# A change to a kernel

A Trainium2 kernel in raw Bass. Each change is traced through the code before it is run; then its result is given, and at the end why.

## The inputs

From the reference program:

~~~python
D_MODEL = 1024
BATCH = 1
SEQ = 512
DEPTH = 2
N_MIXERS = 2
N_A_LAYERS = (DEPTH + 1) // 2
N_B_LAYERS = DEPTH // 2
DIL_CONFIGS = ((128, 1), (512, 4), (2048, 16))
N_GROUPS = len(DIL_CONFIGS)
A_HEADS = 8
A_HEAD_DIM = 128
A_WIDTH = A_HEADS * A_HEAD_DIM
A_QKV_COLS = 3 * N_GROUPS * A_WIDTH
B_HEADS = 8
Q_LORA = 256
KV_LORA = 128
NOPE_DIM = 128
ROPE_DIM = 64
V_DIM = 128
QK_DIM = NOPE_DIM + ROPE_DIM
B_IN_COLS = Q_LORA + KV_LORA + ROPE_DIM
D_FF = 4 * D_MODEL
ROPE_THETA = 10000.0
EPS = 1e-6
Q_BLOCK = 128
NEG_FILL = -1e30
POOL_WINDOWS = (2, 4, 8, 16)
N_POOL_GROUPS = 4
POOL_GROUP_DIM = D_MODEL // 16
POOL_WIDTH = N_POOL_GROUPS * POOL_GROUP_DIM
HEAD_DIM = 64
N_Q_HEADS = D_MODEL // 128
N_KV_HEADS = 2
GROUP = N_Q_HEADS // N_KV_HEADS
Q_WIDTH = N_Q_HEADS * HEAD_DIM
KV_WIDTH = N_KV_HEADS * HEAD_DIM
WINDOW = 128
ROT_DIM = HEAD_DIM // 4
ROPE_THETA_2 = 500000.0
CONV_WIDTH = D_MODEL // 4
CONV_K = 3
N_BRANCHES = 3
FFN_K = 3
ALPHA = (2 * DEPTH) ** 0.25
def setup_inputs(seed=0):
    out = dict(first_inputs(seed))
    for name, value in second_inputs(seed + 1).items():
        if name != "x":
            out[name + "_2"] = value
    return out
def setup_inputs(seed=0):
    import zlib
    import numpy as np
    out = dict(_drawn_inputs(seed))
    spreads = {}
    factors = {'a_q_gain': 6.308,
     'a_k_gain': 5.762,
     'b_q_a_gain': 8.0,
     'b_kv_a_gain': 2.864,
     'b_q_gain': 8.0,
     'b_k_gain': 8.0,
     'pool_scale_2': 2.824,
     'attn_sinks_2': 59.568}
    for name, (base, spread) in spreads.items():
        noise = np.random.default_rng([zlib.crc32(name.encode()), seed]).standard_normal(out[name].shape)
        drawn = base * np.exp(spread * noise) if base else spread * noise
        out[name] = __import__('jax').numpy.asarray(drawn.astype(out[name].dtype))
    for name, factor in factors.items():
        out[name] = (out[name] * factor).astype(out[name].dtype)
    return out
~~~

## The kernel

This version passes the check below. Parts that the changes do not touch are left out, as marked.

~~~python
from contextlib import ExitStack, contextmanager
import numpy as np
import concourse.bass as bass
from concourse import mybir
F32 = mybir.dt.float32
F32R = mybir.dt.float32r
BF16 = mybir.dt.bfloat16
I32 = mybir.dt.int32
ALU = mybir.AluOpType
ACT = mybir.ActivationFunctionType
AX_X = mybir.AxisListType.X
P = 128
S = 512
D = 1024
KT = D // P
# ... lines 16 to 18 left out
NHF = 3
NSQ = 4
# ... lines 21 to 24 left out
UP_SETS = D_FF2 // P // 2
DEPTH2 = 2
# ... lines 27 to 40 left out
L_POOL, L_CONV, L_LN1G, L_LN1B, L_LN2G, L_LN2B, L_SINK = 0, 2, 8, 16, 24, 32, 40
# ... lines 42 to 44 left out
N_LALL = N_LPAR + 2 * P
A_PAIRS2 = dict(slab=36, group=26, sq=24, qk=24, att=16)
FFN_QUARTER = dict(slab=16, group=4, split=8)
# ... lines 48 to 50 left out
H_LAYER = dict(slab=120, group=58, split=4 + 8 + 8 + 2 * UP_SETS + 8, att=16, hl=1, sq=16, ln=2, ts=2, up=UP_SETS)
# ... lines 52 to 60 left out
    def value(self, k=0):
        v = self.n + k
        for per, i in self.terms:
            v = i * per + v
        return v
# ... lines 66 to 71 left out
class Counts:
    NAMES = ("slab", "group", "split", "sq", "qk", "att", "ts", "mp", "hl", "ln", "up")
    def __init__(self):
        self.at = {name: Pos(0) for name in self.NAMES}
    def take(self, name, k=1):
        at = self.at[name]
        self.at[name] = at + k
        return at
    @contextmanager
    def stage(self, **adds):
        start = dict(self.at)
        yield
        for name in self.NAMES:
            went = self.at[name].n - start[name].n
            assert went in (0, adds.get(name, 0)), (name, went, adds)
            self.at[name] = start[name] + adds.get(name, 0)
    @contextmanager
    def loop(self, eng, runs, adds):
        start = dict(self.at)
        with eng.Fori(0, runs) as i:
            for name in self.NAMES:
                self.at[name] = start[name].inside(adds.get(name, 0), i)
            with self.stage(**adds):
                yield i
        for name in self.NAMES:
            self.at[name] = start[name] + runs * adds.get(name, 0)
# ... lines 98 to 102 left out
def add_waits(eng, sem, pos, k=0):
    if pos.terms or pos.n + k > 0:
        eng.wait_ge(sem, pos.value(k))
def block_program(nc, n_slabs, x_in, weights, consts, tables, masks_a, gains, table_h, layer_in, posn, out):
    with ExitStack() as ctx:
        def sb(name, shape, dt=F32):
            return ctx.enter_context(nc.sbuf_tensor(name, shape, dt))
        def sem(name):
            return ctx.enter_context(nc.semaphore(name))
        XT = sb("XT", [P, KT, S])
        HH = sb("HH", [P, KT, S], F32R)
        HL = sb("HL", [P, KT, S], F32R)
# ... lines 115 to 121 left out
        lpar = sb("lpar", [P, N_LALL])
        col = sb("col", [P, 32])
        arena = sb("arena", [P, 42 * S])
        def tiles(at, n=1):
# ... lines 126 to 133 left out
        sq = tiles3(7, NSQ)
# ... lines 135 to 163 left out
        hfH = tiles3(13, NHF)
# ... lines 165 to 168 left out
        sqH = tiles3(20, 4)
# ... lines 170 to 174 left out
        smH = tiles3(36, 2)
        pTH = tiles3(38, 2)
        muH, rsH = tiles(36), tiles(37)
# ... lines 178 to 184 stand in the diff
        acc_free = [sem("acc_free0"), sem("acc_free1")]
        split_src, split_hi, split_done = sem("split_src"), sem("split_hi"), sem("split_done")
        sq_ready, sq_used = sem("sq_ready"), sem("sq_used")
        ts_ready = sem("ts_ready")
        rs_ready, qk_done = sem("rs_ready"), sem("qk_done")
        att_s, att_m, att_e, att_n = sem("att_s"), sem("att_m"), sem("att_e"), sem("att_n")
        att_t, att_c, att_o, att_h = sem("att_t"), sem("att_c"), sem("att_o"), sem("att_h")
        lat_sq, lat_sum, lat_rs = sem("lat_sq"), sem("lat_sum"), sem("lat_rs")
        mp_sq, mp_sum, mp_rs, mp_done = sem("mp_sq"), sem("mp_sum"), sem("mp_rs"), sem("mp_done")
        ang_ready, trig_ready = sem("ang_ready"), sem("trig_ready")
        pool_ready, mix_done = sem("pool_ready"), sem("mix_done")
        rot_done, qh_done = sem("rot_done"), sem("qh_done")
        h_ready = sem("h_ready")
        ln_mean, ln_x = sem("ln_mean"), sem("ln_x")
        dve_held, pe_held = sem("dve_held"), sem("pe_held")
        y_ready, silu_ready = sem("y_ready"), sem("silu_ready")
        block = ctx.enter_context(nc.Block())
        def held(eng, sem):
            eng.sem_inc(sem, 1)
# ... lines 204 to 210 left out
        def wait_taken(eng, g, parts=FREE):
            eng.wait_ge(acc_free[g.mod(2)], g.div(2).times(FREE).value(FREE + parts))
        def wait_used(eng, slab):
            eng.wait_ge(w_used, slab.value(1 + SLOTS))
        @block.sync
# ... lines 216 to 224 stand in the diff
            sp.dma_start(mask_a, masks_a).then_inc(table_load, 16)
            with sp.Fori(1, n_slabs // SLOTS) as i:
                for n in range(SLOTS):
                    sp.wait_ge(w_lo, i * SLOTS + (n + 1 - SLOTS))
                    sp.dma_start(raw[:, n, :], weights[i * SLOTS + n]).then_inc(w_load[n], 16)
# ... lines 230 to 236 stand in the diff
        def _(pool):
            def low_part(n, slab):
                pool.wait_ge(w_hi, slab)
                nc.gpsimd.tensor_tensor(wl[:, n, :], raw[:, n, :], wh[:, n, :], ALU.subtract).then_inc(w_lo, 1)
# ... lines 241 to 246 left out
        def _(act):
# ... lines 248 to 251 left out
            def high_parts(first, k):
                for j in range(k):
                    s = first + j
# ... lines 255 to 257 left out
                    act_f(wh[:, n, :], raw[:, n, :], ACT.Copy).then_inc(w_hi, 1)
            def set_of(nslab, between=None, at=0):
                g, s = c.take("group"), c.take("slab", nslab)
                if between is not None:
                    high_parts(s + SLOTS, at)
                    between()
                    high_parts(s + (SLOTS + at), nslab - at)
                else:
                    high_parts(s + SLOTS, nslab)
                return g, s + (nslab - 1)
# ... lines 268 to 285 stand in the diff
                    act.drain()
                    act_f(rs[:, 0, :], rs[:, 0, :], ACT.Exp, scale=-0.5).then_inc(ts_ready, 1)
                    s = c.take("split", KT)
                    for t in range(KT):
                        write_high(HH[:, t, :], hf[:, t % NHF, :], s + t)
            def attend(steps, width, sm_b, pT_b, scale, exps, out_at):
                a = c.take("att", steps)
                g = c.take("group", steps)
                def e(j):
                    exps(j, a + j)
                def copy(j):
                    w = width(j)
                    act.wait_ge(att_t, (a + j).value(1))
                    act_f(pT_b[:, j % 2, 0:w], flat(g + j, 2 * S, w), ACT.Copy).then_inc(att_c, 1)
                def high(j):
                    act.wait_ge(att_o, (a + j).value(1))
                    act_f(out_at(j), flat(g + j, 3 * S + 256, P), ACT.Copy).then_inc(att_h, 1)
# ... lines 303 to 309 left out
            def a_copy_square(tset, between=None):
                g, last = set_of(4, between, 2)
                wait_used(act, last)
                n = c.take("sq", 4)
                for t in range(4):
# ... lines 315 to 317 left out
                    act_f(sq[:, (n + t).mod(NSQ), :], bank(g, t), ACT.Square).then_inc(sq_ready, 1)
                return g, n
            def a_rms(g, n, q):
                for t in range(4):
                    act.wait_ge(sq_used, (n + t).value(1))
                    act.wait_ge(qk_done, (q + t).value(1))
                    act_f(rs[:, t, :], bank(g, t), ACT.Ln, scale=1.0 / P, bias=cst[:, C_EPS6:C_EPS6 + 1])\
# ... lines 325 to 328 left out
            def a_pair(pair):
# ... lines 330 to 333 left out
                g, last = set_of(4, lambda: a_rms(g2, n2, q + 8), 2)
                wait_used(act, last)
                act_f(vA[:, :, :], ps[:, 4 * g.mod(2):4 * g.mod(2) + 4, :], ACT.Copy).then_inc(acc_free[g.mod(2)], FREE)
                g, last = set_of(2)
                wait_used(act, last)
# ... lines 339 to 346 stand in the diff
                        s = c.take("split", 4)
                        base = 4 * _
                        for t in range(5):
                            if t < 4:
                                if t >= 2:
                                    act.wait_ge(split_src, (s + t).value(-1))
                                else:
                                    add_waits(act, split_src, s, 0)
                                act_f(relu[:, t % 2, :], bank(g, t), ACT.Relu).then_inc(acc_free[g.mod(2)], 1)
# ... lines 356 to 362 stand in the diff
                wait_taken(eng, g + (-2))
# ... lines 364 to 379 stand in the diff
                act_f(lat[:, t, :], bank(g, t), ACT.Copy)
                op = act_f(msq[:, t, :], bank(g, t), ACT.Square)
            op.then_inc(lat_sq, 1)
            act.wait_ge(lat_sum, 1)
            act_f(rs[:, 0, :], bank(g, 0), ACT.Ln, scale=1.0 / 256, bias=cst[:, C_EPS6:C_EPS6 + 1])
            act_f(rs[:, 1, :], bank(g, 1), ACT.Ln, scale=1.0 / 128, bias=cst[:, C_EPS6:C_EPS6 + 1])\
# ... lines 386 to 389 left out
            s = c.take("split", 3)
            for t in range(3):
                write_high(HH[:, t, :], hf[:, t, :], s + t)
            def m_rms(g, first, m2):
                act.wait_ge(mp_sum, m2)
                for t in range(2):
                    op = act_f(rs[:, first + t, :], bank(g, t), ACT.Ln, scale=1.0 / 192,
                               bias=cst[:, C_EPS6:C_EPS6 + 1])
                    op.then_inc(acc_free[g.mod(2)], 2)
                act.drain()
                for t in range(2):
                    act_f(rs[:, first + t, :], rs[:, first + t, :], ACT.Exp, scale=-0.5).then_inc(mp_rs, 1)
            with c.loop(act, 2, M_PAIRS2) as i:
                log_and_exp()
                for half in range(2):
                    m = c.take("mp")
                    gq, last = set_of(1)
                    wait_used(act, last)
                    add_waits(act, lat_rs, Pos(2))
                    for t in range(3):
                        act_f(qm[:, t, :], bank(gq, t), ACT.Copy)
                        op = act_f(msq2[:, t, :], bank(gq, t), ACT.Square)
                    op.then_inc(mp_sq, 1)
                    gk, last = set_of(1)
                    wait_used(act, last)
                    for t in range(2):
                        act_f(kn[:, t, :], bank(gk, t), ACT.Copy)
                        act_f(msq3[:, t, :], bank(gk, t), ACT.Square)
                    act_f(vM[:, :, :], ps[:, 4 * gk.mod(2) + 2:4 * gk.mod(2) + 4, :].rearrange(
                        "p b (t s) -> p (b t) s", s=256), ACT.Copy).then_inc(mp_sq, 1)
                    m_rms(gq, 0, m.times(2).value(1))
                    m_rms(gk, 2, m.times(2).value(2))
                    base = c.at["group"]
                    attend(8, lambda j: S, sm, pT, B_SCALE,
# ... lines 424 to 442 stand in the diff
                act.wait_ge(ln_mean, ln.value(1))
# ... lines 444 to 450 stand in the diff
                act.drain()
                act_f(rsH, rsH, ACT.Exp, scale=-0.5).then_inc(ts_ready, 1)
# ... lines 453 to 459 stand in the diff
                    g, last = set_of(4)
                    wait_used(act, last)
                    s = c.take("split", 2)
                    yb = 4 * (k % 2)
                    for t in range(4):
                        tap = L_TAPS + 2 * 4 * UP_SETS + first + 4 * k + t if isinstance(first, int) else \
                            first + (L_TAPS + 2 * 4 * UP_SETS + 4 * k + t)
                        act_f(ycv[:, yb + t, :], bank(g, t), ACT.Identity, scale=lpar[:, bass.ds(tap, 1)])\
                            .then_inc(y_ready, 1)
                    for t in range(2):
                        wait_taken(act, g, t + 1)
                        act_f(silu[:, t, :], ycv[:, yb + t, :], ACT.Silu).then_inc(silu_ready, 1)
                    for t in range(2):
                        write_high(MH[:, 2 * k + t, :], hfH[:, t, :], s + t)
                set_of(sets)
                set_of(sets)
            with c.loop(act, DEPTH2, H_LAYER) as layer:
                hl = c.take("hl")
                act.wait_ge(h_ready, hl.value(1))
                act.dma_start(lpar[:, :], layer_in[layer]).then_inc(layer_load, 16)
                g, last = set_of(4)
                wait_used(act, last)
                for dst, t in ((u[:, 0, 16:UP], 0), (u[:, 1, 16:UP], 1), (xc[:, 0, :], 2), (xc[:, 1, :], 3)):
                    act_f(dst, bank(g, t), ACT.Copy).then_inc(acc_free[g.mod(2)], 1)
                g, last = set_of(4)
                wait_used(act, last)
                for dst, t in ((gb[:, 0, :], 0), (gb[:, 1, :], 1), (gc[:, 0, :], 2), (gc[:, 1, :], 3)):
                    act_f(dst, bank(g, t), ACT.Copy).then_inc(acc_free[g.mod(2)], 1)
                g, last = set_of(4)
                wait_used(act, last)
                for t in range(4):
                    act_f(qh[:, t, :], bank(g, t), ACT.Copy).then_inc(acc_free[g.mod(2)], 1)
                g, last = set_of(2)
                wait_used(act, last)
                act_f(qh[:, 4, :], bank(g, 0), ACT.Copy).then_inc(acc_free[g.mod(2)], 1)
                vps = bank(g, 1).rearrange("p (t s) -> p t s", s=P)
                act_f(vzH[:, 0, :, 0:64], vps[:, :, 0:64], ACT.Copy).then_inc(acc_free[g.mod(2)], 1)
                act_f(vzH[:, 1, :, 64:P], vps[:, :, 64:P], ACT.Copy).then_inc(acc_free[g.mod(2)], 2)
# ... lines 498 to 510 left out
                def exp_heads(j, a):
# ... lines 512 to 515 left out
                    for h in range(2):
                        op = act_f(smH[:, j % 2, h * w:(h + 1) * w], smH[:, j % 2, h * w:(h + 1) * w], ACT.Exp,
                                   scale=H_SCALE, bias=col[:, b + 16 + h:b + 17 + h],
# ... lines 519 to 522 left out
                with c.loop(act, 2, H_GATES):
                    for b, k in enumerate((1, 2, 1)):
                        before = c.at["group"] + (-1)
                        g, last = set_of(4)
                        wait_used(act, last)
                        wait_taken(act, before)
                        for t in range(4):
                            act_f(sg[:, t, :], bank(g, t), ACT.Sigmoid).then_inc(acc_free[g.mod(2)], 1)
                        set_of(k)
                s = c.take("split", KT)
                for t in range(KT):
# ... lines 534 to 544 stand in the diff
            mm = nc.tensor.matmul
            def slab_set(nslab, per_slab, body, between=None):
                g, s = c.take("group"), c.take("slab", nslab)
                wait_set_free(pe, g)
                for j in range(nslab):
                    pe.wait_ge(w_lo, (s + j).value(1))
                    slot = (s + j).mod(SLOTS)
                    for k in range(per_slab):
                        last = body(g, slot, k, j * per_slab + k)
                    last.then_inc(w_used, 1)
                    if between is not None and j == 1:
                        between()
                return g
            def features(nslab, xh, xl, ready, first=0, n_tiles=4, width=512, per_slab=2, between=None):
                n_k = nslab * per_slab
                def body(g, slot, k, kt):
                    ready(kt)
                    for t in range(n_tiles):
                        at = k * width + t * P
                        for w, x in ((wh, xh), (wh, xl), (wl, xh)):
                            op = mm(bank(g, t), w[:, slot, at:at + P], x[:, first + kt, :],
                                    start=(kt == 0 and w is wh and x is xh), stop=(kt == n_k - 1 and w is wl))
                    return op
                return slab_set(nslab, per_slab, body, between)
# ... lines 569 to 577 left out
            def split_ready(s):
                return lambda kt: pe.wait_ge(split_done, (s + kt).value(1))
            nothing = lambda kt: None
# ... lines 581 to 586 left out
            def norm():
                with c.stage(group=1, sq=8, ts=1, split=8):
                    g = c.take("group")
                    wait_set_free(pe, g)
                    sum_squares(g, ones, sq, None)
                    return c.take("split", KT)
# ... lines 593 to 619 left out
            def wait_last_groups():
                g = c.at["group"]
                wait_taken(pe, g + (-1))
                wait_taken(pe, g + (-2))
            def a_sums(g, n):
                for t in range(4):
                    pe.wait_ge(sq_ready, (n + t).value(1))
                    mm(bank(g, t), ones, sq[:, (n + t).mod(NSQ), :], start=True, stop=True).then_inc(sq_used, 1)
            def a_pair(ready):
# ... lines 629 to 634 left out
                def first():
# ... lines 636 to 651 left out
            def ffn(s1):
                with c.loop(pe, 4, FFN_QUARTER):
                    s = c.take("split", 8)
                    features(4, HH, HL, split_ready(s1))
                    features(4, HH, HL, nothing)
                    features(4, MH, ML, split_ready(s))
                    features(4, MH, ML, nothing)
            pe.sem_inc(w_used, SLOTS)
            pe.wait_ge(const_load, 32)
            s1 = norm()
# ... lines 662 to 670 left out
            s1 = norm()
# ... lines 672 to 676 left out
            s1 = c.take("split", 3)
            for t in range(3):
                split_ready(s1)(t)
            with c.loop(pe, 2, M_PAIRS2):
                for _ in range(2):
                    m = c.take("mp")
                    gq = features(1, HH, HL, nothing, n_tiles=3, width=384)
                    def body(g, slot, k, kt):
# ... lines 685 to 688 left out
                        for t in range(4):
                            for w, x in ((wh, HH), (wl, HH), (wh, HL)):
                                op = mm(bank(g, 2 + t // 2)[:, (t % 2) * 256:(t % 2 + 1) * 256],
                                        x[:, 2, t * P:(t + 1) * P], w[:, slot, 256:512],
                                        start=(t % 2 == 0 and w is wh and x is HH),
                                        stop=(t % 2 == 1 and x is HL), skip_group_check=True)
# ... lines 695 to 706 left out
                    def scores(j, g):
                        h, r = j // 4, slice((j % 4) * P, (j % 4 + 1) * P)
                        mm(flat(g, 0, S), qm[:, h, r], kn[:, h, :], start=True, stop=False)
                        return mm(flat(g, 0, S), qm[:, 2, r], kz[:, h, :], start=False, stop=True)
                    attend(8, scores, lambda j: 4, lambda j, b: vM[:, b, (j // 4) * P:(j // 4 + 1) * P], sm, pT,
                           lambda: pe.wait_ge(mp_done, m.value(1)))
            wait_last_groups()
# ... lines 714 to 729 stand in the diff
                wait_set_free(pe, g)
                sum_squares(g, mean_w, sqH, None)
                return c.take("split", KT)
            def up_part(sets, ready):
                s = c.at["split"]
                for k in range(sets):
                    features(4, HH, HL, ready)
                    c.take("split", 2)
                    c.take("up")
                features(sets, MH, ML, split_ready(s))
# ... lines 740 to 746 stand in the diff
                    for w, x in ((wh, HH), (wh, HL), (wl, HH)):
                        mm(bank(g, 0), w[:, slot, k * 256:k * 256 + P], x[:, kt, :],
                           start=(kt == 0 and w is wh and x is HH), stop=(kt == KT - 1 and w is wl))
                    for t in range(4):
                        for w, x in ((wh, HH), (wl, HH), (wh, HL)):
                            op = mm(bank(g, 1)[:, t * P:(t + 1) * P], x[:, kt, t * P:(t + 1) * P],
                                    w[:, slot, k * 256 + P:(k + 1) * 256],
                                    start=(kt == 0 and t == 0 and w is wh and x is HH),
                                    stop=(kt == KT - 1 and x is HL), skip_group_check=True)
                    return op
                gkv = slab_set(2, 4, kv)
                g = c.take("group")
                wait_set_free(pe, g)
                pe.wait_ge(layer_load, hl.times(16).value(16))
                for t in range(2):
                    pe.wait_ge(pool_ready, hl.times(2).value(t + 1))
                    mm(bank(g, t), lpar[:, L_MIX + t * P:L_MIX + (t + 1) * P], pooled[:, t, :], start=True, stop=True)\
                        .then_inc(mix_done, 1)
                s4 = c.take("split", 4)
                g = c.take("group")
# ... lines 767 to 774 left out
                def scores(j, g):
                    t, n = j // 4, j % 4
                    keys = slice(0, P) if n == 0 else slice((n - 1) * P, (n + 1) * P)
# ... lines 778 to 787 left out
                pe.wait_ge(split_done, s4.value(4))
                held(pe, pe_held)
                with c.loop(pe, 2, H_GATES):
                    for k, first in ((1, 0), (2, 2), (1, 6)):
                        features(4, HH, HL, nothing)
                        features(k, MH, ML, nothing, first=first)
                s = c.take("split", KT)
# ... lines 795 to 809 stand in the diff
            v = nc.vector
            def split(count, make, buf, dst, own=False):
                s = c.take("split", count)
                add_waits(dve, split_done, s, 0)
                for t in range(count + 1):
                    if t < count:
                        if t >= NHF:
                            dve.wait_ge(split_done, (s + t).value(1 - NHF))
                        make(t, buf[:, t % NHF, :]).then_inc(split_src, 1)
                    if t >= 1:
                        dve.wait_ge(split_hi, (s + t).value(0))
                        h, lo = dst(t - 1)
                        v.tensor_tensor(lo, buf[:, (t - 1) % NHF, :], h, ALU.subtract).then_inc(split_done, 1)
            def parts(H, L, first=0):
                return lambda t: (H[:, first + t, :], L[:, first + t, :])
            def norm(gain):
                with c.stage(group=1, sq=8, ts=1, split=8):
                    ts = c.take("ts")
                    dve.drain()
                    dve.wait_ge(ts_ready, ts.value(1))
                    split(KT, lambda t, tile: v.scalar_tensor_tensor(
                        out=tile, in0=XT[:, t, :], scalar=par[:, gain + t:gain + t + 1], in1=rs[:, 0, :],
                        op0=ALU.mult, op1=ALU.mult), hf, parts(HH, HL))
# ... lines 833 to 873 left out
            def a_tile(hd_tile, n):
# ... lines 875 to 885 left out
                if is_k and g3 == 0:
                    op = v.tensor_tensor(x, t1, t2, ALU.add)
                else:
                    by = lambda y: y.rearrange("p (l r) -> p r l", r=4)
                    op = v.tensor_tensor(x.rearrange("p (r l) -> p r l", r=4), by(t1), by(t2), ALU.add)
                op.then_inc(qk_done, 1)
            def a_pair(pair):
# ... lines 893 to 895 left out
                c.take("group", 5)
                c.take("slab", 18)
                def reduce(j, g):
                    v.tensor_tensor_reduce(out=sm[:, j % 2, :], in0=flat(g, 0, 768),
                                           in1=mask_a[:, (j % 4) * 768:(j % 4 + 1) * 768], scale=1.0, scalar=NEG,
                                           op0=ALU.add, op1=ALU.max, accum_out=col[:, j % 2:j % 2 + 1])
# ... lines 902 to 909 stand in the diff
                            wait_taken(dve, g, t + 1)
# ... lines 911 to 922 stand in the diff
                for half in range(2):
                    a_pair(i * 2 + half)
            residual(4, 0)
            residual(4, 1)
            norm(P_FFN)
            ffn()
            norm(P_MIX + 8)
# ... lines 930 to 934 left out
            split(3, lambda t, tile: v.scalar_tensor_tensor(
                out=tile, in0=lat[:, t, :], scalar=par[:, gains3[t]:gains3[t] + 1], in1=rs[:, t // 2, :],
                op0=ALU.mult, op1=ALU.mult), hf, parts(HH, HL))
# ... lines 938 to 941 left out
            dve.wait_ge(split_done, c.at["split"].value(0))
# ... lines 943 to 948 left out
            with c.loop(dve, 2, M_PAIRS2) as i:
                for half in range(2):
# ... lines 951 to 964 left out
                    v.tensor_tensor(qm[:, 2, :], t1, t2, ALU.add)
                    dve.wait_ge(mp_rs, m.times(4).value(4))
                    for h in range(2):
                        v.scalar_tensor_tensor(out=kn[:, h, :], in0=kn[:, h, :], scalar=par[:, P_BKN:P_BKN + 1],
                                               in1=rs[:, 2 + h, :], op0=ALU.mult, op1=ALU.mult)
                        r = slice(64 * h, 64 * h + 64)
# ... lines 971 to 975 left out
                    def out_at(j):
                        at = slice((j % 4) * P, (j % 4 + 1) * P)
                        return MH[:, (i * 2 + half) * 2 + j // 4, at], ML[:, (i * 2 + half) * 2 + j // 4, at]
                    attend(8, reduce, normalise_row(S), out_at)
# ... lines 980 to 986 stand in the diff
                dve.drain()
                v.tensor_scalar(t1H, t1H, ROUND, ROUND, ALU.add, ALU.subtract)
                dve.drain()
                for part in (6.28125, 0.0019350051879882812, 3.0199157663446332e-07):
                    v.scalar_tensor_tensor(out=dst, in0=t1H, scalar=-part, in1=dst, op0=ALU.mult, op1=ALU.add)
                    dve.drain()
                if shift:
                    v.tensor_scalar(dst, dst, TWO_PI / 4, None, ALU.add)
# ... lines 995 to 1003 left out
            reduced(ang, 0)
            reduced(red, 1)
            v.memset(kzH[64:P, 0, :], 0.0)
# ... lines 1007 to 1019 stand in the diff
                ln, ts = c.take("ln"), c.take("ts")
                dve.drain()
                wait_taken(dve, g)
                for t in range(KT):
                    v.tensor_tensor(XT[:, t, :], XT[:, t, :], muH, ALU.subtract).then_inc(ln_x, 1)
# ... lines 1025 to 1043 stand in the diff
                    g, _ = skip_set(4)
                    yb = 4 * (k % 2)
                    def tap(w, t):
                        at = L_TAPS + w * 4 * UP_SETS + 4 * k + t
                        return lpar[:, bass.ds(first + at, 1)]
                    for w in (1, 0):
                        for t in range(4):
                            if w:
                                dve.wait_ge(y_ready, n.times(4).value(t + 1))
                            y = ycv[:, yb + t, 2 - w:S]
                            op = v.scalar_tensor_tensor(out=y, in0=bank(g, t)[:, 0:S - 2 + w], scalar=tap(w, t), in1=y,
                                                        op0=ALU.mult, op1=ALU.add)
                            if not w:
                                op.then_inc(acc_free[g.mod(2)], 1)
                        dve.drain()
                    def make(t, tile):
                        dve.wait_ge(silu_ready, n.times(2).value(t + 1))
                        return v.tensor_tensor(tile, silu[:, t, :], ycv[:, yb + 2 + t, :], ALU.mult)
                    split(2, make, hfH, parts(MH, ML, 2 * k))
                residual(sets, 0)
                residual(sets, 1)
            with c.loop(dve, DEPTH2, H_LAYER):
# ... lines 1066 to 1156 left out
                with c.loop(dve, 2, H_GATES) as half:
                    for b, k in enumerate((1, 2, 1)):
                        gg, _ = skip_set(4)
                        g, last = skip_set(k)
                        wait_used(dve, last)
# ... lines 1162 to 1167 left out
                        for t in range(4):
                            v.tensor_tensor(sqH[:, t, :], bank(g, t), sg[:, t, :], ALU.mult)\
                                .then_inc(acc_free[g.mod(2)], 1)
                        dve.drain()
                        for t in range(4):
                            m = mg[:, half * 4 + t, :]
                            op = v.tensor_tensor(m, m, sqH[:, t, :], ALU.add)
                            if b == 2:
                                op.then_inc(split_src, 1)
                        dve.drain()
                s = c.take("split", KT)
                for t in range(KT):
                    dve.wait_ge(split_hi, (s + t).value(1))
                    v.tensor_tensor(HL[:, t, :], mg[:, t, :], HH[:, t, :], ALU.subtract).then_inc(split_done, 1)
                residual(4, 0, ALPHA)
                residual(4, 1, ALPHA)
                layer_norm(L_LN1G, L_LN1B, ALPHA)
                dve.drain()
                with c.loop(dve, 2, H_PART) as part:
                    up_part(4, part * 16)
# ... lines 1188 to 1194 stand in the diff
    w = w.reshape(kt // per if kt >= per else 1, min(kt, per), P, n // width, width)
    w = w.transpose(3, 0, 2, 1, 4).reshape(-1, P, min(kt, per) * width)
    out = np.zeros((w.shape[0], P, SLAB), w.dtype)
    out[:, :, :w.shape[2]] = w
    return out
def weight_stream(a):
    out = []
    w = a["a_w_qkv"][0].reshape(D, 3, A_GROUPS, A_HEADS, P)
    for pair in range(A_HEADS // 2):
        h = slice(2 * pair, 2 * pair + 2)
        qk = w[:, 0:2, :, h, :].transpose(0, 1, 3, 2, 4).reshape(D, 12 * P)
        out.append(slabs(qk, 512))
        out.append(slabs(w[:, 2, 1:3, h, :].reshape(D, 4 * P), 512))
        out.append(slabs(w[:, 2, 0, h, :].reshape(D, 2 * P), 256))
    out.append(slabs(a["a_w_o"][0], 512))
    def ffn(layer):
        for q in range(4):
            out.append(slabs(a["ffn_w1"][layer][:, q * 1024:(q + 1) * 1024], 512))
            out.append(slabs(a["ffn_w2"][layer][q * 1024:(q + 1) * 1024, :], 512))
    ffn(0)
# ... lines 1215 to 1237 left out
        for half in range(2):
# ... lines 1239 to 1244 left out
        for first, sets in ((0, 4), (4, 4), (8, UP_SETS - 8)):
# ... lines 1246 to 1286 left out
        for half in range(2):
# ... lines 1288 to 1316 left out
        for at, name in ((L_LN1G, "ln1_g_2"), (L_LN1B, "ln1_b_2"), (L_LN2G, "ln2_g_2"), (L_LN2B, "ln2_b_2")):
# ... lines 1318 to 1349 left out
~~~

## The check

Each version is built for the chip and then run in the instruction-level simulator with its race detector on. The run must end, and the outputs must be finite and agree with the reference within bounds. A version can fail by a data race, a semaphore race, a deadlock, NaN or inf, wrong values, a read of memory that it has not written, or a refusal by the build. The simulator fills memory that was never written with NaN and refuses most reads of bytes that still belong to an earlier tile. The race detector takes semaphore waits and drains, with what follows from them, as order. Queue order serves between TensorE's matmuls and transposes, except in the row-tile case below; on another engine it does not order a compute instruction's write after an earlier compute instruction's read, whatever the distance. It also counts as data races, when nothing orders them, two engines on one PSUM bank and 32-partition quadrant, reads included; two matmuls from different row tiles of one tiling mode into one bank and quadrant; and two Pool instructions in which different Q7 cores both read or both write the same 16 partitions, the cores being counted from each operand's start partition. A wait on an engine's compute instruction covers its earlier compute instructions. Most reads of SBUF or PSUM bytes last written under another tensor's name are refused, padding included.

## Change 1, to the kernel above

~~~diff
--- before.py
+++ after.py
@@ -178,7 +178,8 @@
         t1H, t2H = tiles(40), tiles(41)
         ps = ctx.enter_context(nc.psum_tensor("ps", [P, 8, S], F32))
         psf = ps[:, :, :].rearrange("p b s -> p (b s)")
-        x_load, const_load, out_done = sem("x_load"), sem("const_load"), sem("out_done")
+        x_load = [sem(f"x_load{n}") for n in range(4)]
+        const_load, out_done = sem("const_load"), sem("out_done")
         table_load, table_h_load, layer_load = sem("table_load"), sem("table_h_load"), sem("layer_load")
         w_load = [sem(f"w_load{i}") for i in range(SLOTS)]
         w_hi, w_lo, w_used = sem("w_hi"), sem("w_lo"), sem("w_used")
@@ -216,9 +217,8 @@
         def _(sp):
             sp.dma_start(cst[:, :], consts).then_inc(const_load, 16)
             sp.dma_start(par[:, :], gains).then_inc(const_load, 16)
-            for n in range(2):
-                half = slice(4 * n, 4 * n + 4)
-                sp.dma_start(XT[:, half, :], x_in[:, half, :]).then_inc(x_load, 16)
+            for n in range(4):
+                sp.dma_start(XT[:, 2 * n:2 * n + 2, :], x_in[:, 2 * n:2 * n + 2, :]).then_inc(x_load[n], 16)
             for n in range(SLOTS):
                 sp.dma_start(raw[:, n, :], weights[n]).then_inc(w_load[n], 16)
             sp.dma_start(tab, tables).then_inc(table_load, 16)
@@ -230,7 +230,7 @@
             for n in range(n_slabs - n_slabs % SLOTS, n_slabs):
                 sp.wait_ge(w_lo, n + 1 - SLOTS)
                 sp.dma_start(raw[:, n % SLOTS, :], weights[n]).then_inc(w_load[n % SLOTS], 16)
-            sp.wait_ge(split_done, TOTAL_SPLITS)
+            sp.wait_ge(h_ready, 1 + DEPTH2)
             sp.dma_start(out, XT[:, :, :]).then_inc(out_done, 16)
             sp.wait_ge(out_done, 16)
         @block.gpsimd
@@ -268,18 +268,29 @@
             def write_high(dst, src, s):
                 act.wait_ge(split_src, s.value(1))
                 act_f(dst, src, ACT.Copy).then_inc(split_hi, 1)
-            def squares(src_tiles, buf, before):
-                n = c.take("sq", len(src_tiles))
+            def squares(n, src_tiles, buf, before):
                 for t, src in enumerate(src_tiles):
                     before(t)
                     add_waits(act, sq_used, n, t + 1 - NSQ)
                     act_f(buf[:, (n + t).mod(NSQ), :], src, ACT.Square).then_inc(sq_ready, 1)
-                return n
-            def norm(before):
-                with c.stage(group=1, sq=8, ts=1, split=8):
-                    before()
+            early = []
+            def first_squares():
+                g = c.at["group"] + (-2)
+                n = c.take("sq", 4)
+                squares(n, [XT[:, t, :] for t in range(4)], sq, lambda t: wait_taken(act, g, t + 1))
+                early.append(n)
+            def norm(before=None):
+                with c.stage(group=1, sq=8 if before else 4, ts=1, split=8):
+                    last = c.at["group"] + (-1)
                     g = c.take("group")
-                    n = squares([XT[:, t, :] for t in range(KT)], sq, lambda t: None)
+                    if before:
+                        n = c.take("sq", KT)
+                        squares(n, [XT[:, t, :] for t in range(KT)], sq, before)
+                    else:
+                        n = early.pop()
+                        c.take("sq", 4)
+                        squares(n + 4, [XT[:, t, :] for t in range(4, KT)], sq,
+                                lambda t: wait_taken(act, last, t + 1))
                     act.wait_ge(sq_used, n.value(KT))
                     act_f(rs[:, 0, :], bank(g, 0), ACT.Ln, scale=1.0 / D, bias=cst[:, C_EPS6:C_EPS6 + 1])\
                         .then_inc(acc_free[g.mod(2)], FREE)
@@ -339,8 +350,8 @@
                 act_f(vB[:, :, :], ps[:, 4 * g.mod(2):4 * g.mod(2) + 4, 0:256], ACT.Copy).then_inc(acc_free[g.mod(2)], FREE)
                 attend(8, lambda j: 768, sm, pT, A_SCALE, exp_row(768, sm, lambda j: sm[:, j % 2, :], A_SCALE),
                        lambda j: MH[:, pair * 2 + j // 4, j % 4:S:4])
-            def ffn():
-                with c.loop(act, 4, FFN_QUARTER):
+            def ffn(between):
+                def quarter(between=None):
                     for _ in range(2):
                         g, last = set_of(4)
                         wait_used(act, last)
@@ -356,7 +367,11 @@
                             if t >= 1:
                                 write_high(MH[:, base + t - 1, :], hf[:, (t - 1) % NHF, :], s + (t - 1))
                     set_of(4)
-                    set_of(4)
+                    set_of(4, between, 3)
+                with c.loop(act, 3, FFN_QUARTER):
+                    quarter()
+                with c.stage(**{n: k for n, k in FFN_QUARTER.items()}, sq=4 if between is first_squares else 0):
+                    quarter(between)
             def wait_last_groups(eng):
                 g = c.at["group"]
                 wait_taken(eng, g + (-1))
@@ -364,16 +379,16 @@
             log_and_exp()
             high_parts(Pos(0), SLOTS)
             act.wait_ge(const_load, 32)
-            norm(lambda: act.wait_ge(x_load, 32))
+            norm(lambda t: act.wait_ge(x_load[t // 2], 16))
             with c.loop(act, 2, A_PAIRS2) as i:
                 log_and_exp()
                 for half in range(2):
                     a_pair(i * 2 + half)
             set_of(4)
-            set_of(4)
-            norm(lambda: wait_last_groups(act))
-            ffn()
-            norm(lambda: wait_last_groups(act))
+            set_of(4, first_squares, 3)
+            norm()
+            ffn(first_squares)
+            norm()
             g, last = set_of(4)
             wait_used(act, last)
             for t in range(4):
@@ -424,19 +439,22 @@
                            exp_row(S, sm, lambda j: flat(base + j, 0, S), B_SCALE),
                            lambda j: MH[:, (i * 2 + half) * 2 + j // 4, (j % 4) * P:(j % 4 + 1) * P])
             set_of(4)
-            set_of(4)
-            norm(lambda: wait_last_groups(act))
+            set_of(4, first_squares, 3)
+            norm()
             act.dma_start(arena[:, 2 * S:4 * S + 256], table_h).then_inc(table_h_load, 16)
             act.dma_start(posf.bitcast(I32), posn).then_inc(table_h_load, 16)
-            ffn()
+            def copy_high(s, first, g):
+                for t in range(4):
+                    wait_taken(act, g, t + 1)
+                    act_f(HH[:, first + t, :], XT[:, first + t, :], ACT.Copy).then_inc(split_hi, 1)
+            stream = c.at["split"] + 32
+            ffn(lambda: copy_high(stream, 0, c.at["group"] + (-2)))
+            c.take("split", KT)
+            copy_high(stream, 4, c.at["group"] + (-1))
             act.wait_ge(ang_ready, 1)
             act_f(sinH, ang, ACT.Sin)
             act_f(cosH, red, ACT.Sin).then_inc(trig_ready, 1)
-            wait_last_groups(act)
-            s = c.take("split", KT)
-            for t in range(KT):
-                act_f(HH[:, t, :], XT[:, t, :], ACT.Copy).then_inc(split_hi, 1)
-            def layer_norm(gamma):
+            def layer_norm(beta):
                 log_and_exp()
                 g = c.take("group")
                 ln = c.take("ln")
@@ -444,7 +462,8 @@
                 act_f(muH, bank(g, 0), ACT.Copy).then_inc(acc_free[g.mod(2)], FREE)
                 g = c.take("group")
                 x0 = ln.times(KT)
-                n = squares([XT[:, t, :] for t in range(KT)], sqH,
+                n = c.take("sq", KT)
+                squares(n, [XT[:, t, :] for t in range(KT)], sqH,
                             lambda t: act.wait_ge(ln_x, x0.value(t + 1)))
                 act.wait_ge(sq_used, n.value(KT))
                 act_f(rsH, bank(g, 0), ACT.Ln, bias=cst[:, C_EPS5:C_EPS5 + 1]).then_inc(acc_free[g.mod(2)], FREE)
@@ -453,7 +472,9 @@
                 c.take("ts")
                 s = c.take("split", KT)
                 for t in range(KT):
-                    write_high(HH[:, t, :], XT[:, t, :], s + t)
+                    act.wait_ge(split_src, (s + t).value(1))
+                    act_f(HH[:, t, :], hfH[:, t % NHF, :], ACT.Identity,
+                          bias=lpar[:, beta + t:beta + t + 1]).then_inc(split_hi, 1)
             def up_part(sets, first):
                 for k in range(sets):
                     n = c.take("up")
@@ -534,11 +555,11 @@
                     write_high(HH[:, t, :], mg[:, t, :], s + t)
                 set_of(4)
                 set_of(4)
-                layer_norm(0)
+                layer_norm(L_LN1B)
                 with c.loop(act, 2, H_PART) as part:
                     up_part(4, part * 16)
                 up_part(UP_SETS - 8, 32)
-                layer_norm(1)
+                layer_norm(L_LN2B)
         @block.tensor
         def _(pe):
             c = Counts()
@@ -714,16 +735,15 @@
             features(4, MH, ML, nothing)
             features(4, MH, ML, nothing)
             ffn(norm())
-            s1 = c.take("split", KT)
-            for t in range(KT):
-                split_ready(s1)(t)
+            c.take("split", KT)
             def layer_norm():
-                wait_last_groups()
+                halves = [c.at["group"] + (-2), c.at["group"] + (-1)]
                 g = c.take("group")
                 c.take("ln")
                 c.take("ts")
                 wait_set_free(pe, g)
                 for t in range(KT):
+                    wait_taken(pe, halves[t // 4], t % 4 + 1)
                     op = mm(bank(g, 0), mean_w, XT[:, t, :], start=(t == 0), stop=(t == KT - 1))
                 op.then_inc(ln_mean, 1)
                 g = c.take("group")
@@ -740,7 +760,7 @@
                 features(sets, MH, ML, nothing)
             with c.loop(pe, DEPTH2, H_LAYER):
                 hl = c.take("hl")
-                features(4, HH, HL, nothing)
+                features(4, HH, HL, split_ready(c.at["split"] + (-KT)))
                 features(4, HH, HL, nothing)
                 gq = features(4, HH, HL, nothing)
                 def kv(g, slot, k, kt):
@@ -795,15 +815,10 @@
                 features(4, HH, HL, split_ready(s))
                 features(4, HH, HL, nothing)
                 s1 = layer_norm()
-                for t in range(KT):
-                    split_ready(s1)(t)
-                held(pe, pe_held)
                 with c.loop(pe, 2, H_PART):
-                    up_part(4, nothing)
+                    up_part(4, split_ready(s1))
                 up_part(UP_SETS - 8, nothing)
-                s1 = layer_norm()
-                for t in range(KT):
-                    split_ready(s1)(t)
+                layer_norm()
         @block.vector
         def _(dve):
             c = Counts()
@@ -902,8 +917,8 @@
                     negate(j, A_SCALE)
                 attend(8, reduce, normalise_row(768),
                        lambda j: (MH[:, pair * 2 + j // 4, j % 4:S:4], ML[:, pair * 2 + j // 4, j % 4:S:4]))
-            def ffn():
-                with c.loop(dve, 4, FFN_QUARTER):
+            def ffn(after_first=None):
+                def quarter(between=None):
                     for half in range(2):
                         g, _ = skip_set(4)
                         def make(t, tile):
@@ -911,12 +926,19 @@
                             return v.tensor_tensor(tile, relu[:, t % 2, :], relu[:, t % 2, :], ALU.mult)
                         split(4, make, hf, parts(MH, ML, 4 * half))
                     residual(4, 0)
+                    if between is not None:
+                        between()
                     residual(4, 1)
+                with c.loop(dve, 3, FFN_QUARTER):
+                    quarter()
+                with c.stage(**FFN_QUARTER):
+                    quarter(after_first)
             for n in range(2):
                 dve.sem_inc(acc_free[n], FREE)
             dve.sem_inc(qk_done, 4)
             dve.wait_ge(const_load, 32)
-            dve.wait_ge(x_load, 32)
+            for n in range(4):
+                dve.wait_ge(x_load[n], 16)
             norm(P_MIX)
             dve.wait_ge(table_load, 32)
             with c.loop(dve, 2, A_PAIRS2) as i:
@@ -980,7 +1002,6 @@
             residual(4, 0)
             residual(4, 1)
             norm(P_FFN + 8)
-            ffn()
             dve.wait_ge(table_h_load, 32)
             def reduced(dst, shift):
                 v.tensor_scalar(t1H, dst, 1.0 / TWO_PI, 0.25 * shift, ALU.mult, ALU.add)
@@ -1007,13 +1028,18 @@
             v.memset(kzH[0:64, 1, :], 0.0)
             v.memset(vzH[:, 0, :, 64:P], 0.0)
             v.memset(vzH[:, 1, :, 0:64], 0.0).then_inc(ang_ready, 1)
+            def copy_low(s, first):
+                for t in range(4):
+                    dve.wait_ge(split_hi, (s + t).value(first + 1))
+                    v.tensor_tensor(HL[:, first + t, :], XT[:, first + t, :], HH[:, first + t, :], ALU.subtract)\
+                        .then_inc(split_done, 1)
+            stream = c.at["split"] + 32
+            ffn(lambda: copy_low(stream, 0))
+            c.take("split", KT)
+            copy_low(stream, 4)
+            dve.sem_inc(split_src, KT)
             dve.wait_ge(trig_ready, 1)
             v.tensor_scalar(cosH, cosH, cst[:, C_ISROT:C_ISROT + 1], cst[:, C_NOTROT:C_NOTROT + 1], ALU.mult, ALU.add)
-            s = c.take("split", KT)
-            dve.sem_inc(split_src, KT)
-            for t in range(KT):
-                dve.wait_ge(split_hi, (s + t).value(1))
-                v.tensor_tensor(HL[:, t, :], XT[:, t, :], HH[:, t, :], ALU.subtract).then_inc(split_done, 1)
             dve.drain().then_inc(h_ready, 1)
             def layer_norm(gamma, beta, after):
                 g = c.take("group", 2)
@@ -1025,19 +1051,22 @@
                 dve.drain()
                 dve.wait_ge(ts_ready, ts.value(1))
                 s = c.take("split", KT)
-                for t in range(KT):
-                    v.tensor_tensor(XT[:, t, :], XT[:, t, :], rsH, ALU.mult)
-                dve.drain()
-                for t in range(KT):
-                    v.tensor_scalar(XT[:, t, :], XT[:, t, :], lpar[:, gamma + t:gamma + t + 1],
-                                    lpar[:, beta + t:beta + t + 1], ALU.mult, ALU.add).then_inc(split_src, 1)
-                for t in range(KT):
-                    dve.wait_ge(split_hi, (s + t).value(1))
-                    v.tensor_tensor(HL[:, t, :], XT[:, t, :], HH[:, t, :], ALU.subtract).then_inc(split_done, 1)
-                if after is not None:
-                    dve.drain()
-                    for t in range(KT):
-                        v.tensor_scalar(XT[:, t, :], XT[:, t, :], after, None, ALU.mult)
+                for t in range(KT + 1):
+                    if t < KT:
+                        if t >= NHF:
+                            dve.wait_ge(split_done, (s + t).value(1 - NHF))
+                        v.scalar_tensor_tensor(out=hfH[:, t % NHF, :], in0=XT[:, t, :],
+                                               scalar=lpar[:, gamma + t:gamma + t + 1], in1=rsH,
+                                               op0=ALU.mult, op1=ALU.mult).then_inc(split_src, 1)
+                    if t >= 1:
+                        tile, bias = hfH[:, (t - 1) % NHF, :], lpar[:, beta + t - 1:beta + t]
+                        dve.wait_ge(split_hi, (s + t).value(0))
+                        if after is not None:
+                            v.tensor_scalar(XT[:, t - 1, :], tile, bias, after, ALU.add, ALU.mult)
+                        else:
+                            v.tensor_scalar(XT[:, t - 1, :], tile, bias, None, ALU.add)
+                        v.scalar_tensor_tensor(out=HL[:, t - 1, :], in0=tile, scalar=bias, in1=HH[:, t - 1, :],
+                                               op0=ALU.add, op1=ALU.subtract).then_inc(split_done, 1)
             def up_part(sets, first):
                 for k in range(sets):
                     n = c.take("up")
@@ -1188,7 +1217,6 @@
                 up_part(UP_SETS - 8, 32)
                 layer_norm(L_LN2G, L_LN2B, None)
                 dve.drain().then_inc(h_ready, 1)
-TOTAL_SPLITS = 8 + 8 + 32 + 8 + 3 + 8 + 32 + 8 + DEPTH2 * H_LAYER["split"]
 def slabs(w, width):
     k, n = w.shape
     kt, per = k // P, SLAB // width
~~~

### Trace

1. Hunks in order.
- Semaphores: `x_load` becomes four.
- SP: four XT loads of two tiles each; the final wait becomes `h_ready` 1 + DEPTH2.
- ACT `squares`/`norm`: squares of XT 0..3 move to `first_squares`, run inside the last weight set; `sq` count is split 4 + 4.
- ACT `ffn`: three looped quarters and one peeled, with `between`.
- ACT main: the stream's HH 0..3 copies go into the last quarter; LN writes HH from `hfH` plus beta.
- PE: split waits move into `features`; LN waits per tile; one `held` goes.
- DVE: peeled quarter with `copy_low`; the angle work moves before `ffn`; LN is pipelined through `hfH`.
- `TOTAL_SPLITS` is removed.

2. Loads. Each `x_load[n]` takes one DMA, +16. ACT waits `x_load[t // 2]` at 16: t=0 gives 0, t=3 gives 1, t=7 gives 3. DVE waits all four before `norm(P_MIX)`. One in-flight DMA per semaphore is what the Trainium skill's DMA page asks for. Closed.

3. The end. `dve.drain().then_inc(h_ready, 1)` fires once before the layers and once per layer: 3 = 1 + DEPTH2. It drains after LN2's last XT write, so the output DMA reads final data.

4. Which group does `first_squares` wait for? `set_of` has taken group G before `between`, so `c.at["group"] + (-2)` is G-1, the first residual half. `wait_taken(act, g, t + 1)` then asks FREE + (G-1)//2·FREE + t+1. In `norm`, `last` is read before the take and is G, for tiles 4..7. The body of `residual` is left out, so whether its increment sits on each XT write is not visible; callers use partial counts in the same way.

5. Square counters and slots. Early n takes 4 and writes slots 0..3, waiting `sq_used` at n-3..n. `norm` passes n+4: t=0 waits n+1, t=3 waits n+4, then `sq_used` n+8. PE takes 8 in its stage. ACT's `stage` gets sq=4 inside norm, and 4 outside it or in the peeled quarter: 8 again. The peeled stage asserts slab 16, group 4, split 8, sq 4: four sets of 4 slabs, two takes of 4, one of 4. For `copy_high` sq=0 and went=0. The asserts hold.

6. Could early squares overwrite bytes still in use? `sq` is arena tiles 7..10. In each pair `a_copy_square` writes it before attention fills MH. Attention buffers and relu/hf are finished before the G-1 residual that ACT waited for: DVE's residual follows its splits, and PE has run G-1, after its attention matmuls. A wait on an engine's compute instruction covers its earlier compute instructions, so any overlap is ordered.

7. Deadlock with `at=3`? ACT first does high parts s+SLOTS..s+SLOTS+2, which need PE to have used slabs up to s+2. PE needs only slabs s..s+3, whose high parts were made SLOTS earlier. Then ACT waits for residual G-1, which depends on PE's finished set. In the stream case DVE's `copy_low` waits on ACT's `split_hi`; ACT's wait is for residual(4, 0), which comes before `copy_low` on DVE, and PE's set G does not wait for DVE's later work. No cycle.

8. Stream copies. `stream = c.at["split"] + 32` on both engines before a 32-split ffn. ACT increments `split_hi` for HH 0..3, then 4..7; DVE waits stream+1..+4, then +5..+8. Does ACT overwrite HH while PE reads it? The last quarter's HH reads precede set G-1, which has been taken. HL is the same. DVE's read of XT after its own residual is ordered by DVE acc_free → ACT copy → `split_hi`. `sem_inc(split_src, KT)` comes after those waits, so no earlier `split_src` wait can be met by it.

9. PE at the layer start. `split_ready(c.at["split"] + (-KT))`: layer 0 gives the stream's 8, layer 1 gives LN2's 8, the last entry in H_LAYER's split. Four slabs of two give kt 0..7. The inner H_PART loop waits the same s1 each trip, monotone and harmless. The removed `held` stood after waits in front of a loop; the waits are now inside it.

10. PE LN. `halves` are the last two groups; t=0 waits half 0 part 1, t=7 half 1 part 4. DVE's subtraction of muH follows `ln_mean` through ACT's acc_free. Ordered.

11. DVE LN. t=0 writes hfH 0, inc `split_src`; t=1 writes hfH 1, waits `split_hi` s+1, writes XT 0 and HL 0. t=3 waits `split_done` s+1, meaning tile 0's HL is done and its ACT read too, before slot 0 is reused. t=8 waits s+8. The RAW on hfH goes through `split_src` and `split_hi`; the XT overwrite follows the stt that read it. Values: HH = round(hf+β), HL = (hf+β)−HH, XT = (hf+β)·α (without α in LN2), as before up to rounding. The drain before the loop covers earlier hfH readers on DVE, and the earlier splits waited for ACT.

12. New operands. ACT Identity with a `[P,1]` bias is legal. `tensor_scalar` mixes a pointer and an immediate, within the Vector page's scalar operands; the start partitions are all 0. Is lpar reloaded under ACT's beta read? The reload follows `h_ready`, which follows every HL, and so every ACT HH write. Closed.

13. Angle work before ffn. It writes ang, red, t1H/t2H (tiles 40, 41), kzH and vzH. ffn then writes hf and relu. Would these overlap? The layouts are left out. The table DMA into tiles 2..4.5 already ran beside ffn in the passing code, so that part is safe; for ang, red and kzH nothing printed decides it. Against what precedes it, DVE's norm has finished with rs, and attention is long done. ACT's Sin waits `ang_ready`, still after ffn.

14. Weighing. No printed line gives a fault; counters, asserts and buffer reuse agree. The riskiest access is DVE's early angle writes, whose layout is unseen. The riskiest visible one is the hfH slot reuse, closed by `dve.wait_ge(split_done, (s + t).value(1 - NHF))`. The forecast is a pass; if not, corrupted angles would most likely show as a race or wrong values.

Verdict before the run: it passes the check (chance of passing: 77 in 100).

### Result

The version passed the check.

## Why change 1 passed

A near version failed with a data race:

~~~text
RaceCondition: Single-core race (core 0)
WRITE(arena) without proper synchronization with prior op READ(arena) which is DVE instruction #1272, but this WRITE is only synchronized with DVE instructions through #1271.
Prior Instruction I-11881 : DVE TensorScalarPtr out=[dt.float32@XT_set:[[4096, 128], [1, 512]]] in=[dt.float32@arena_set+6656:[[21504, 128], [1, 512]], dt.float32@lpar_set+16:[[436, 128], [1, 1]], 1.4142135623730951] op0=AluOpType.add reverse0=False op1=AluOpType.mult reverse1=False apply_transpose=False is_tensor_scalar_addr=False is_scalar_tensor_tensor=False is_tensor_tensor_scan=False negate_second_output=False 
[cut]
~~~

From that version to this one:

~~~diff
--- before.py
+++ after.py
@@ -1062,10 +1062,10 @@
                         tile, bias = hfH[:, (t - 1) % NHF, :], lpar[:, beta + t - 1:beta + t]
                         dve.wait_ge(split_hi, (s + t).value(0))
-                        v.scalar_tensor_tensor(out=HL[:, t - 1, :], in0=tile, scalar=bias, in1=HH[:, t - 1, :],
-                                               op0=ALU.add, op1=ALU.subtract).then_inc(split_done, 1)
                         if after is not None:
                             v.tensor_scalar(XT[:, t - 1, :], tile, bias, after, ALU.add, ALU.mult)
                         else:
                             v.tensor_scalar(XT[:, t - 1, :], tile, bias, None, ALU.add)
+                        v.scalar_tensor_tensor(out=HL[:, t - 1, :], in0=tile, scalar=bias, in1=HH[:, t - 1, :],
+                                               op0=ALU.add, op1=ALU.subtract).then_inc(split_done, 1)
             def up_part(sets, first):
                 for k in range(sets):
~~~

The riskiest place is the three-slot reuse of `hfH` in the pipelined DVE `layer_norm`. Each slot has three readers: ACT's `HH` write, `tensor_scalar` into `XT`, and `scalar_tensor_tensor` into `HL`. At t=3, DVE waits `split_done` at s+1 and then rewrites slot 0. Here `.then_inc(split_done, 1)` sits on the `HL` instruction, issued after the `XT` one, so the wait covers both DVE reads. DVE's earlier `split_hi` wait covers ACT's.

The near version put the `HL` instruction and its increment first. The wait then reached #1271, and the `XT` read, #1272, stayed uncovered. The message fits: `arena_set+6656` is 13·512, slot 0 of `hfH`; `lpar_set+16` is `L_LN1B`, tile 0; 1.4142135623730951 is `ALPHA`. The writing instruction is cut from the message; likely it is the t=3 write of slot 0.

The deciding rule comes from the check's text: on an engine other than TensorE, queue order does not order a compute instruction's write after an earlier compute instruction's read, and a wait on an engine's compute instruction covers its earlier compute instructions. The message's "only synchronized with DVE instructions through #1271" shows it applied. Whether the near version would go wrong on the chip is not run.

The trace in hindsight. The forecast was right. Step 11 decided it: it ran t=0, 1, 3 and 8 and found the `split_done` wait, which step 14 named as the closing line. It argued only "tile 0's HL is done and its ACT read too" and left out the `XT` instruction, which reads the same slot. That read is covered only because it is issued before the incrementing one. "the XT overwrite follows the stt that read it" is true; what orders it is `split_src`, then `split_hi`.

Steps 4, 6, 7 and 13 leaned on left-out lines: `residual`, the attention buffers, `high_parts`, and the places of `ang`, `red` and `kzH`. The pass settles those doubts for the checker only.

To carry over. When a rotating buffer on VectorE is freed by a semaphore, list every reader of the slot and check that the increment waited for sits on the last one issued on its engine or on a later compute instruction or drain of that engine, since the wait covers none of that engine's compute instructions issued after the increment.
